# A change to a kernel

A Trainium2 kernel in raw Bass. Each change is traced through the code before it is run; then its result is given, and at the end why.

## The inputs

From the reference program:

~~~python
D_MODEL = 2048
BATCH = 1
SEQ = 256
DEPTH = 1
D_MIX = D_MODEL
HEAD_DIM = 128
ATT_HEADS = (D_MIX // 2) // HEAD_DIM
D_ATT = ATT_HEADS * HEAD_DIM
D_RNN = D_MIX - D_ATT
RNN_BLOCKS = 8
RNN_BLOCK = D_RNN // RNN_BLOCKS
CONV_WIDTH = 4
LRU_C = 8.0
Q_BLOCK = 128
COL_Q = 0
COL_K = COL_Q + D_ATT
COL_V = COL_K + D_ATT
COL_F = COL_V + D_ATT
COL_RX = COL_F + ATT_HEADS
COL_RG = COL_RX + D_RNN
D_IN_PROJ = COL_RG + D_RNN
N_GROUPS = 4
EXPERTS_PER_GROUP = 8
N_EXPERTS = N_GROUPS * EXPERTS_PER_GROUP
TOP_K_INNER = 2
D_EXPERT = D_MODEL // 8
D_PLE = 256
FORGET_BIAS_INIT = 2.0
EPS = 1e-6
N_HEADS_DIFF = 6
N_HEADS_MOBA = 4
N_HEADS_DIL = 6
N_SELF_HEADS = N_HEADS_DIFF + N_HEADS_MOBA + N_HEADS_DIL
W_DIFF = N_HEADS_DIFF * HEAD_DIM
W_MOBA = N_HEADS_MOBA * HEAD_DIM
W_DIL = N_HEADS_DIL * HEAD_DIM
MIX_WIDTH = W_DIFF + W_MOBA + W_DIL
DIFF_QK_DIM = HEAD_DIM // 2
MOBA_BLOCK = 256
MOBA_TOPK = 3
MOBA_Q_CHUNK = 64
DIL_PAIRS = ((128, 1), (512, 4), (2048, 16))
N_MEM = 256
def setup_inputs(seed=0):
    out = dict(first_inputs(seed))
    for name, value in second_inputs(seed + 1).items():
        if name != "x":
            out[name + "_2"] = value
    return out
def setup_inputs(seed=0):
    import zlib
    import numpy as np
    out = dict(_drawn_inputs(seed))
    spreads = {}
    factors = {'mix_norm': 3.053,
     'q_norm': 5.334,
     'k_norm': 5.74,
     'b_rec_gate': 8.0,
     'b_in_gate': 8.0,
     'ple_norm': 8.0,
     'g_mix_2': 3.879,
     'diff_lambda_2': 5.557,
     'diff_subln_2': 6.719,
     'g_cross_2': 8.0,
     'g_mem_2': 8.0,
     'g_ffn_2': 4.649,
     'conv_b_2': 31.081,
     'g_final_2': 7.756}
    for name, (base, spread) in spreads.items():
        noise = np.random.default_rng([zlib.crc32(name.encode()), seed]).standard_normal(out[name].shape)
        drawn = base * np.exp(spread * noise) if base else spread * noise
        out[name] = __import__('jax').numpy.asarray(drawn.astype(out[name].dtype))
    for name, factor in factors.items():
        out[name] = (out[name] * factor).astype(out[name].dtype)
    return out
~~~

## The kernel

This version passes the check below. Parts that the changes do not touch are left out, as marked.

~~~python
import math
from contextlib import ExitStack
import numpy as np
import concourse.bass as bass
from concourse import mybir
F32 = mybir.dt.float32
F32R = mybir.dt.float32r
BF16 = mybir.dt.bfloat16
I32 = mybir.dt.int32
ALU = mybir.AluOpType
ACT = mybir.ActivationFunctionType
AX_X = mybir.AxisListType.X
P = 128
S = 256
TT = S // P
D = 2048
KT = D // P
HEADS1 = 8
RNN_T = 8
N_GROUPS, PER_GROUP = 4, 8
N_EXPERTS = N_GROUPS * PER_GROUP
D_EXPERT = 256
D_PLE = 256
N_DIFF, N_MOBA, N_DIL = 6, 4, 6
# ... lines 25 to 34 left out
SLOTS = 64
PAIRS = N_EXPERTS // 2
# ... lines 37 to 54 left out
END2 = tuple(sum(8 if b[0] == VAL else 4 for b in BLOCKS2[:i + 1]) for i in range(len(BLOCKS2)))
FIRST2 = 7
# ... lines 57 to 62 stand in the diff
NORM2 = 8
V_GAIN = 0
# ... lines 65 to 70 left out
DIFF_SCALE = 64 ** -0.5
HEAD_SCALE = 128 ** -0.5
class Count:
    def __init__(self):
        self.n, self.i, self.per, self.end = 0, None, 0, 0
    def enter(self, i, per, start=0):
        self.i, self.per, self.first, self.start = i, per, self.n, start
# ... lines 78 to 80 left out
    def at(self, k=0, div=1, mul=1):
        v = (self.n + k) // div * mul
        if self.i is None:
            return v
        assert self.per % div == 0
        turn = self.per // div * mul
        return self.i * turn + (v - self.start * turn)
def program(nc, I, out):
    ctx = ExitStack()
    with ctx:
        def sb(name, shape, dt=F32):
            return ctx.enter_context(nc.sbuf_tensor(name, shape, dt))
        def sem(name):
            return ctx.enter_context(nc.semaphore(name))
        h = sb("h", [P, TT, D])
        vec = sb("vec", [P, N_VEC])
        ident = sb("ident", [P, P])
        mean = sb("mean", [P, P])
# ... lines 99 to 104 stand in the diff
        sp8 = sb("sp8", [P, RNN_T])
        lru_t = sb("lru_t", [P, 6, RNN_T])
        qg = sb("qg", [P, 2])
        pick = sb("pick", [P, 16])
        stat = sb("stat", [P, 2, 4])
# ... lines 110 to 112 left out
        def at(name, kb, shape, dt=F32):
            off = int(kb * 1024)
            assert off + (2 if dt == BF16 else 4) * int(np.prod(shape[1:])) <= size, (name, off, shape, size)
            return nc.alloc_sbuf_tensor_at(name, shape, dt, offset=base + off)
# ... lines 117 to 121 left out
        xh, xl = xhl[:, 0, :, :], xhl[:, 1, :, :]
        xg = at("xg", 64, [P, 2, KT, 2 * P])
        xT = at("xT", 64, [P, KT, S])
        ring_size = 96 * 1024
        base, size = base + ring_size, size - ring_size
        hs = at("hs", 0, [P, TT, D])
# ... lines 128 to 171 left out
        key = at("key", 20, [P, TT, N_EXPERTS])
        desc = at("desc", 20.5, [P, TT, N_EXPERTS])
        desc4 = at("desc4", 21, [P, TT, N_GROUPS])
        g_sh = at("g_sh", 21.25, [P, TT, N_GROUPS])
        g_e = at("g_e", 21.5, [P, TT, N_GROUPS])
# ... lines 177 to 188 stand in the diff
        tri = at("tri", 23, [P, P])
        iota = at("iota", 90.75, [P, SLOTS])
        G = at("G", 23, [P, TT, N_EXPERTS * SLOTS], BF16)
        GT = at("GT", 31, [P, 2, S], F32R)
        taken = at("taken", 22.625, [P, TT, N_EXPERTS], BF16)
        pos = at("pos", 91, [P, TT, N_EXPERTS])
# ... lines 195 to 204 left out
        sg = at("sg", 69, [P, 2, 256])
        hid = at("hid", 71, [P, 2, 256])
        hid_t = at("hid_t", 16, [P, 2, P])
        ov_w = at("ov_w", 49, [P, KT, 256])
        phl = at("phl", 33, [P, 2, KT, S], F32R)
        ph, pl = phl[:, 0, :, :], phl[:, 1, :, :]
        upb = at("upb", 73, [P, TT, D])
        pT = at("pT", 24, [P, 2, S])
        pT_h = at("pT_h", 26, [P, 2, S], F32R)
        pT_l = at("pT_l", 28, [P, 2, S], F32R)
        gate = at("gate", 65, [P, 2, 1024])
        qk2 = at("qk2", 0, [P, 32, S])
        v2 = at("v2", 32, [P, TT, N_SELF * P])
        bias = at("bias", 48, [P, N_SELF, S])
        mem = at("mem", 64, [P, TT, D])
# ... lines 220 to 246 left out
        tp = [ctx.enter_context(nc.psum_tensor(f"tp{b}", [P, 512], F32)) for b in range(2)]
        ps = [ctx.enter_context(nc.psum_tensor(f"ps{b}", [P, 512], F32)) for b in range(2)]
# ... lines 249 to 254 left out
        chunk_used = sem("chunk_used")
        acc_free = [sem(f"acc_free{b}") for b in range(2)]
        act_step, dve_step = sem("act_step"), sem("dve_step")
        x_in = [sem(f"x_in{i}") for i in range(4)]
        vec_in, ident_in = sem("vec_in"), sem("ident_in")
# ... lines 260 to 266 stand in the diff
        f_split, f_done, f_z, f_y, f_abs, c_ready = (sem(n) for n in
                                                     ("f_split", "f_done", "f_z", "f_y", "f_abs", "c_ready"))
# ... lines 269 to 275 left out
        pt_mm, pt_copy, o_mm, o_hi, o_lo = sem("pt_mm"), sem("pt_copy"), sem("o_mm"), sem("o_hi"), sem("o_lo")
        o_sq = sem("o_sq")
# ... lines 278 to 288 stand in the diff
        w_ready, y_hi, y_ready = sem("w_ready"), sem("y_hi"), sem("y_ready")
        ov_list, ov_in, ov_pe, ov_act, ov_dve = (sem(n) for n in ("ov_list", "ov_in", "ov_pe", "ov_act", "ov_dve"))
        p_in, pT_ready, gate_ready = sem("p_in"), sem("pT_ready"), sem("gate_ready")
        half_done = sem("half_done")
# ... lines 293 to 304 left out
        def _(sp):
            n = Count()
            def load(pieces):
                r = n.n % RING
                if n.n >= RING:
                    sp.wait_ge(chunk_used, n.at(1 - RING))
# ... lines 311 to 328 left out
            for c in range(RING):
                if c < 4:
                    for t in range(TT):
                        sp.dma_start(h[:, t, c * 512:(c + 1) * 512],
                                     I["x"][0, t * P:(t + 1) * P, c * 512:(c + 1) * 512]).then_inc(x_in[c], 16)
# ... lines 334 to 446 left out
        def _(pool):
            pool.dma_start(ident[:, :], I["ident"]).then_inc(ident_in, 16)
            pool.dma_start(vec[:, :], I["vec"]).then_inc(vec_in, 16)
            pool.wait_ge(n_tp, 3)
            pool.dma_start(lamv[:, :, :], I["diff_lambda_2"].broadcast_to((P, 4, 64))).then_inc(lam_in, 16)
            pool.dma_start(tab[:, :], I["rel_bias_table_2"]).then_inc(small_in, 16)
            pool.dma_start(onehot[:, :], I["onehot"]).then_inc(small_in, 16)
            pool.dma_start(addend[:, :], I["addend"]).then_inc(small_in, 16)
            pool.dma_start(iscale[:, :], I["iscale"]).then_inc(small_in, 16)
            pool.wait_ge(b_f, 1)
            pool.dma_start(frev_d, frev[:, :]).then_inc(b_out, 16)
            pool.dma_start(w_rec[:, :, :], I["w_rec_gate"][0].rearrange("n i j -> i n j")).then_inc(gates_in, 16)
            pool.dma_start(w_ing[:, :, :], I["w_in_gate"][0].rearrange("n i j -> i n j")).then_inc(gates_in, 16)
            pool.wait_ge(consts, 1)
            pool.dma_start(f_raw[:, 0:KT * 8], I["w_f"]).then_inc(late_in, 16)
            pool.dma_start(negsel[:, :, :], I["negsel"]).then_inc(late_in, 16)
            pool.dma_start(causal[:, :], I["causal"]).then_inc(late_in, 16)
            pool.wait_ge(gate_mm, RNN_T)
            pool.memset(rt_raw[:, KT * N_ROUTER:], 0.0).then_inc(rt_pad, 1)
            pool.dma_start(rt_raw[:, 0:KT * N_ROUTER], I["w_router"]).then_inc(rt_in, 16)
            pool.wait_ge(b_out, 16)
            pool.dma_start(skew_d, frev_d.rearrange("u (a m) -> u a m", a=1).broadcast_to((N_SELF, P, 384))).then_inc(b_rows, 16)
            pool.wait_ge(o_lo, HEADS1)
            pool.wait_ge(rnn_lo, 2)
            pool.dma_start(pT[:, :, :], I["pT"]).then_inc(p_in, 16)
            pool.dma_start(desc[:, :, :], I["desc"]).then_inc(moe_in, 16)
# ... lines 473 to 489 stand in the diff
            pool.wait_ge(a_lo, FF_T // 2)
            pool.wait_ge(a_hi, FF_T // 2)
            pool.dma_start(gfin[:, :], I["g_final_2"].rearrange("(a n) -> a n", a=1).broadcast_to((P, D))).then_inc(gf_in, 16)
# ... lines 493 to 525 left out
        def pair_cols(g):
            return slice(g * P, g * P + P)
# ... lines 528 to 536 stand in the diff
            norms = Count()
            spreads = Count()
            def three(o, wh, wl, ah_, al_, first, last, weights_stationary):
# ... lines 540 to 565 left out
            def feature_chunk(o, ahl, c):
# ... lines 567 to 570 left out
                mm.then_inc(chunk_used, 1)
# ... lines 572 to 578 left out
            def wide_features(ahl, before, first=0):
# ... lines 580 to 592 left out
                for c, w in ahead:
                    half(w, c, 1).then_inc(chunk_used, 1)
# ... lines 595 to 617 left out
            def tokens(operand, chunks=KT // 2, before=None):
                o = take()
                for c in range(chunks):
                    if before:
                        before(c)
                    token_chunk(o, operand, c, chunks)
            def current(k):
                return xh[:, k, :], xl[:, k, :]
            def norm_step(src, k, g):
                if 8 * k + g >= 2:
                    pe.wait_ge(n_lo, 8 * k + g - 1)
                for j in range(2):
                    f = slice((2 * g + j) * P, (2 * g + j + 1) * P)
                    for t in range(TT):
                        mm = pe.transpose(tp[g % 2][:, j * S + t * P:j * S + t * P + P], src[:, t, f], ident[:, :])
                mm.then_inc(n_tp, 1)
# ... lines 634 to 643 left out
            def leading(src, there=lambda g: None, rows=True, idle=0, there_after=None, made=0, begin=0):
                k = norms.n
                norms.n += 1
                def before(c):
                    now = made + 2 * (c - begin)
                    for g in range(now, now + 2) if made <= now < 8 else ():
                        there(g)
                        norm_step(src, k, g)
                    if c == 0:
                        run_in(idle)
                        if there_after:
                            there_after()
                    pe.wait_ge(n_lo, 8 * k + c + 1)
                    if c == 7 and rows:
                        spread_rows()
                return before
            def beside(src, there):
                k = norms.n
                norms.n += 1
                def before(c):
# ... lines 664 to 666 left out
            def added_before(ago=4):
                at_block = bl.n
                def there(g):
                    if g % 2 == 0:
                        q = at_block - ago + g // 2
                        pe.wait_ge(acc_free[q % 2], q // 2 + 1)
                return there
            def scored(a, s, operands, scores_extra=None):
                A = AT[a]
# ... lines 676 to 689 left out
            def turned(a, u):
                A = AT[a]
# ... lines 692 to 699 left out
            def valued(a, u, v):
                A = AT[a]
# ... lines 702 to 714 left out
            def attend(a, operands, values, scores_extra=None, fill=lambda s, half: None, ready=lambda s, half: None):
                N = AT[a]["units"]
# ... lines 717 to 796 left out
            def mix1(k):
                if k < HEADS1:
                    return o1[:, 0, k, :], o1[:, 1, k, :]
                return rnn_h[:, k - HEADS1, :], rnn_l[:, k - HEADS1, :]
            def mix1_ready(c):
                if c < HEADS1 // 2:
# ... lines 803 to 812 stand in the diff
                    before(k // 2)
                w = slice(k * N_ROUTER, k * N_ROUTER + P)
                mm = three(ps[0][:, 0:S], rt_hi[:, w], rt_lo[:, w], xh[:, k, :], xl[:, k, :], k == 0, k == KT - 1, True)
            mm.then_inc(rt_mm, 1)
            pe.wait_ge(rt_copy, 1)
# ... lines 818 to 826 stand in the diff
            pe.matmul(ps[0][:, 32:64], tri_b[:, :], taken[:, 1, :], start=False, stop=True, skip_group_check=True)
# ... lines 828 to 841 stand in the diff
                o = use()
# ... lines 843 to 849 left out
            def scatter(g, k):
# ... lines 851 to 855 left out
                pe.matmul(o[:, :], GT[:, g % 2, q], yl[:, cs], start=False, stop=True, skip_group_check=True).then_inc(t_done, 1)
            def transpose(g):
                pe.wait_ge(hid_ready, g + 1)
# ... lines 859 to 866 left out
            def weights():
                o = use()
                for g in range(PAIRS):
                    for m in range(3 * TT):
                        mm = pe.matmul(o[:, 2 * g:2 * g + 2], G[:, m % TT, pair_cols(g)], c3[:, m // TT, m % TT, 2 * g:2 * g + 2],
                                       start=m == 0, stop=m == 3 * TT - 1, skip_group_check=True)
                mm.then_inc(t_done, 1)
            def gate_up(g, c):
# ... lines 875 to 890 stand in the diff
            def down(g, j):
                step = STEPS * g + 4 + j
                s0 = GROUP[step % STEP]
                if j == 0:
                    pe.wait_ge(hid_lo, g + 1)
# ... lines 896 to 901 left out
                for c in range(2):
                    for b in range(2):
                        for e in range(2):
                            r = slice(64 * e, 64 * e + 64)
                            n5 = slice(b * 512, b * 512 + 512)
                            mm = pe.matmul(acc[c][r, n5], hid_t[:, j, r], mw[:, s0 + 2 * e + c, n5], start=j == 0, stop=j == 1,
                                           skip_group_check=True)
                mm.then_inc(w_used, 1)
# ... lines 910 to 915 stand in the diff
                if g < PAIRS - 2:
# ... lines 917 to 919 left out
            for g in range(PAIRS):
# ... lines 921 to 936 left out
            with pe.If(count > 0):
                pe.wait_ge(y_ready, 2 * PAIRS)
                after_steps(pe)
                for k in range(KT // 2):
                    if k >= 2:
                        pe.wait_ge(ov_act, k - 1)
# ... lines 943 to 949 left out
                pe.wait_ge(ov_act, KT // 2)
# ... lines 951 to 973 left out
            def last_scatter(k):
                pe.wait_ge(y_ready, 2 * (PAIRS - 1) + (1 if k < 4 else 2))
# ... lines 976 to 1080 left out
            made = Count()
# ... lines 1082 to 1109 left out
        def _(act):
# ... lines 1111 to 1114 left out
            norms, rows = Count(), Count()
# ... lines 1116 to 1123 left out
            def consume(k):
                for _ in range(k):
                    split(AHEAD)
                    n.n += 1
            def own(ins):
                ins.then_inc(act_step, 1)
                steps.n += 1
# ... lines 1131 to 1140 left out
            def norm_part(hi, g):
                k = norms.n
                act.wait_ge(n_tp, 8 * k + g + 1)
                for j in range(2):
                    kt = 2 * g + j
                    o = act.activation(hi[:, kt, :], tp[g % 2][:, j * S:(j + 1) * S], ACT.Copy,
                                       scale=col(V_GAIN + k * KT + kt))
                o.then_inc(n_hi, 1)
# ... lines 1149 to 1161 left out
            def exps(a, s):
                A = AT[a]
                sneg, e, _ = A["t"]
# ... lines 1165 to 1175 left out
            def copied(a, u):
                A = AT[a]
# ... lines 1178 to 1183 left out
            def attend(a, outputs, beside):
                N = AT[a]["units"]
# ... lines 1186 to 1261 left out
            act.activation(z_y[:, :], z_n[:, :], ACT.Exp, scale=-1.0).then_inc(f_y, 1)
            act.wait_ge(ms_mm, 1)
            act.activation(inv[:, :], ps[0][0:8, :], ACT.Sqrt, bias=eps[0:8, 0:1]).then_inc(ms_root, 1)
            consume(1)
            act.wait_ge(inv_ready, 1)
            act.activation(inv_h[:, :], inv[:, :], ACT.Copy).then_inc(inv_hi, 1)
            consume(11)
            bl.n += 2
            def out1(u):
                act.wait_ge(o_mm, u + 1)
                act.activation(o1[:, 0, u, :], bank(AT[0], "outs", u)[:, 0:S], ACT.Copy).then_inc(o_hi, 1)
# ... lines 1273 to 1283 left out
            act.activation(rnn_h[:, 0:6, :], gel[:, 0:6, :], ACT.Copy).then_inc(rnn_hi, 1)
            gelu(slice(6, 8), 1)
            act.wait_ge(rnn_ready, 2)
            act.activation(rnn_h[:, 6:8, :], gel[:, 6:8, :], ACT.Copy).then_inc(rnn_hi, 1)
            consume(8)
            act.wait_ge(rt_in, 16)
            act.wait_ge(rt_pad, 1)
            act.activation(rt_hi[:, :], rt_raw[:, :], ACT.Copy).then_inc(rt_e, 1)
# ... lines 1292 to 1311 stand in the diff
                               ACT.Copy).then_inc(acc_free[bl.n % 2], 1)
                bl.n += 1
# ... lines 1314 to 1322 left out
            tu = Count()
            def quad_slots(q):
# ... lines 1325 to 1333 stand in the diff
                act.wait_ge(w_used, STEPS * (g + 1))
                for b in range(2):
# ... lines 1336 to 1351 stand in the diff
                if g < PAIRS - 2:
                    gathered(g // 2 + 1, g % 2 * 4 + q)
                tu.n += 1 if g else 0
            for g in range(PAIRS):
                if g:
                    evict(g - 1)
                moved(g, 0)
                moved(g, 1)
# ... lines 1360 to 1366 stand in the diff
                transposed(g)
                moved(g, 3)
                if g % 2 and g // 2 + 2 < PAIRS // 2:
                    quad_slots(g // 2 + 2)
            n.end = N_CHUNKS
            count = act.value_load(over_i[0:1, 0:1], min_val=0, max_val=MAX_OVER)
            act.wait_ge(w_used, STEPS * PAIRS - STEP + 2)
            split(0)
            split(1)
            evict(PAIRS - 1)
            with act.If(count > 0):
# ... lines 1378 to 1385 stand in the diff
                    act.wait_ge(ov_dve, i * OV_DVE + OV_DVE)
            split(2)
            split(3)
            for b in range(4):
                if b == 0:
                    lead(h, hs[:, 0, :], lambda: act.wait_ge(last_added, 8), ph)
                    act.wait_ge(n_inv, rows.n)
# ... lines 1393 to 1399 left out
                act.wait_ge(chunk_used, n.n)
                act.wait_ge(acc_free[b % 2], bl.n // 2)
                for t in range(TT):
                    o = act.activation(gate[:, b % 2, t * 512:(t + 1) * 512], acc[bl.n % 2][:, t * 512:(t + 1) * 512], ACT.Sigmoid,
                                       scale=rstd2[:, (rows.n - 1) % 2, t:t + 1])
# ... lines 1405 to 1414 left out
            def out2(u):
                q, k = tiles2(u)
                act.wait_ge(o_mm, HEADS1 + u + 1)
                if u < N_DIFF:
                    act.wait_ge(o_lo, HEADS1 + u + 1)
                    act.activation(qk2[:, k, :], qk2[:, q, :], ACT.Square).then_inc(o_sq, 1)
                else:
                    act.activation(qkr[:, k, :], bank(AT[1], "outs", u)[:, 0:S], ACT.Copy).then_inc(o_hi, 1)
            def beside_heads(s, half):
# ... lines 1424 to 1429 left out
                if half == 0 and 1 <= g <= N_DIFF // 2:
                    act.wait_ge(qk_ready, 8 + g)
                    act.activation(qkr[:, N_DIFF + 2 * g - 2:N_DIFF + 2 * g, :], qk2[:, 2 * g - 2:2 * g, :], ACT.Copy).then_inc(rnn_hi, 1)
# ... lines 1433 to 1500 left out
        def _(dve):
# ... lines 1502 to 1505 left out
            norms, rows, spreads = Count(), Count(), Count()
# ... lines 1507 to 1513 left out
            def consume(k):
                for _ in range(k):
                    split(AHEAD)
                    n.n += 1
            def own(ins):
                ins.then_inc(dve_step, 1)
                steps.n += 1
            def mine():
                dve.wait_ge(dve_step, steps.at())
# ... lines 1523 to 1559 left out
            def norm_part(hi, lo, g):
                k = norms.n
                dve.wait_ge(n_hi, 8 * k + g + 1)
                for j in range(2):
                    kt = 2 * g + j
                    o = dve.scalar_tensor_tensor(lo[:, kt, :], tp[g % 2][:, j * S:(j + 1) * S],
                                                 col(V_GAIN + k * KT + kt), hi[:, kt, :], ALU.mult, ALU.subtract)
                o.then_inc(n_lo, 1)
# ... lines 1568 to 1579 left out
            def add_block(cols):
                b = bl.n % 2
                dve.wait_ge(acc_free[1 - b], bl.at(1, 2))
                hh = h[:, :, cols]
# ... lines 1584 to 1603 left out
            def attend(a, bias_of, scale_of, outputs, fill=lambda s: None, late=False):
                A = AT[a]
                comps, N = A["comps"], A["units"]
                first = [sum(comps[:u]) for u in range(N)]
# ... lines 1608 to 1801 left out
            dve.tensor_tensor_scan(c_cum[0:8, :], z_1[:, :], z_f[:, :], 0.0, ALU.mult, ALU.add).then_inc(c_ready, 1)
# ... lines 1803 to 1806 left out
            dve.tensor_tensor(inv_l[:, :], inv[:, :], inv_h[:, :], ALU.subtract).then_inc(inv_lo, 1)
# ... lines 1808 to 1820 left out
            def out1(u):
                dve.wait_ge(o_hi, u + 1)
                dve.tensor_tensor(o1[:, 1, u, :], bank(AT[0], "outs", u)[:, 0:S], o1[:, 0, u, :], ALU.subtract).then_inc(o_lo, 1)
# ... lines 1824 to 1827 left out
            def low(tiles, part):
                dve.wait_ge(rnn_hi, part)
                dve.tensor_tensor(rnn_l[:, tiles, :], gel[:, tiles, :], rnn_h[:, tiles, :], ALU.subtract).then_inc(rnn_lo, 1)
# ... lines 1831 to 1843 left out
            low(slice(0, 6), 1)
# ... lines 1845 to 1851 stand in the diff
                if b == 2:
                    dve.wait_ge(rt_e, 2)
# ... lines 1854 to 1876 stand in the diff
            dve.wait_ge(rt_read, 1)
            def per(k, like):
                return r_s[:, k, :].unsqueeze(2).to_broadcast(like)
# ... lines 1880 to 1892 left out
            dve.tensor_tensor(g_sh[:, :, :], gl, per(0, [P, TT, N_GROUPS]), ALU.subtract).then_inc(rt_read, 1)
# ... lines 1894 to 1903 left out
            first_max(oh1[:, :, :], 2, em[:, :, :], key[:, :, :], desc[:, :, :], N_EXPERTS)
            own(dve.scalar_tensor_tensor(em[:, :, :], oh1[:, :, :], -3e38, em[:, :, :], ALU.mult, ALU.add))
            mine()
            first_max(oh2[:, :, :], 4, em[:, :, :], key[:, :, :], desc[:, :, :], N_EXPERTS)
            dve.tensor_tensor(r_s[:, 6, :], r_s[:, 4, :], r_s[:, 2, :], ALU.subtract).then_inc(rt_read, 1)
# ... lines 1909 to 1914 stand in the diff
            mine()
# ... lines 1916 to 1921 left out
            own(dve.tensor_tensor(comb[:, :, :], oh1[:, :, :], per(10, [P, TT, N_EXPERTS]), ALU.mult))
# ... lines 1923 to 1953 stand in the diff
            mine()
            own(dve.tensor_tensor_scan(over[:, 2, :], over[:, 3, :], over[:, 1, :], 0.0, ALU.mult, ALU.add))
# ... lines 1956 to 1965 left out
            own(dve.tensor_tensor(over_eq[:, :, :], over_eq[:, :, :], iota[:, 0:N_EXPERTS].unsqueeze(1).to_broadcast(wide), ALU.mult))
            mine()
            own(dve.tensor_reduce(over_f[:, 1:MAX_OVER + 2], over_eq[:, :, :], AX_X, ALU.add))
            mine()
# ... lines 1970 to 1984 stand in the diff
                mine()
                dve.sem_inc(t_read[b], 1)
                dve.sem_inc(w_ready, 1)
                tu.n += 1
            def evict(g):
                for b in range(2):
                    dve.wait_ge(y_hi, 2 * g + b + 1)
                    cs = slice(b * 1024, (b + 1) * 1024)
                    dve.scalar_tensor_tensor(yl[:, cs], acc[b][:, :], w_slot[:, g:g + 1], yh[:, cs], ALU.mult,
                                             ALU.subtract).then_inc(y_ready, 1)
# ... lines 1995 to 2001 left out
            for g in range(PAIRS):
                if g:
                    evict(g - 1)
# ... lines 2005 to 2011 stand in the diff
                tu.n += 1
                moved(g, 3)
            n.end = N_CHUNKS
# ... lines 2015 to 2019 left out
            with dve.If(count > 0):
                after_steps(dve)
                with dve.Fori(0, count) as i:
                    ex = dve.value_load(over_i[0:1, bass.ds(i + 1, 1)], min_val=0, max_val=N_EXPERTS - 1)
                    dve.wait_ge(ov_pe, i * OV_PE + (OV_X + 2))
                    dve.wait_ge(ov_act, i * OV_ACT + (OV_X + 1))
                    dve.tensor_tensor(hid.rearrange("p a b -> p (a b)"), sg.rearrange("p a b -> p (a b)"), ps[1][:, :],
                                      ALU.mult).then_inc(ov_dve, 1)
                    for k in range(8):
                        dve.wait_ge(ov_pe, i * OV_PE + (OV_X + 3 + k))
                        hh = h[:, k % 2, k // 2 * 512:k // 2 * 512 + 512]
                        dve.scalar_tensor_tensor(hh, acc[0][:, k % 2 * 512:k % 2 * 512 + 512], combo[:, k % 2, bass.ds(ex, 1)], hh,
                                                 ALU.mult, ALU.add).then_inc(ov_dve, 1)
                    dve.wait_ge(ov_dve, i * OV_DVE + OV_DVE)
            def last_adds(first):
                for k in range(first, first + 2):
                    dve.wait_ge(last_done, k + 1)
                    hh = h[:, k % 2, k // 2 * 512:k // 2 * 512 + 512]
                    dve.tensor_tensor(hh, last_sum[k], hh, ALU.add).then_inc(last_added, 1)
# ... lines 2039 to 2050 left out
            def ple_block(cols, b):
# ... lines 2052 to 2070 left out
                hh = h[:, :, cols]
# ... lines 2072 to 2087 left out
            def projected():
                kind, t, _, _ = BLOCKS2[ev.n]
# ... lines 2090 to 2259 left out
def _constants():
# ... lines 2261 to 2274 left out
    scale = np.array([DIFF_SCALE] * N_DIFF + [HEAD_SCALE] * (N_MOBA + N_DIL), np.float64)
# ... lines 2276 to 2290 left out
def kernel(**inputs):
# ... lines 2292 to 2305 left out
    def rows(x):
# ... lines 2307 to 2319 left out
~~~

## The check

Each version is built for the chip and then run in the instruction-level simulator with its race detector on. The run must end, and the outputs must be finite and agree with the reference within bounds. A version can fail by a data race, a semaphore race, a deadlock, NaN or inf, wrong values, a read of memory that it has not written, or a refusal by the build. The simulator fills memory that was never written with NaN and refuses most reads of bytes that still belong to an earlier tile. The race detector takes semaphore waits and drains, with what follows from them, as order. Queue order serves between TensorE's matmuls and transposes, except in the row-tile case below; on another engine it does not order a compute instruction's write after an earlier compute instruction's read, whatever the distance. It also counts as data races, when nothing orders them, two engines on one PSUM bank and 32-partition quadrant, reads included; two matmuls from different row tiles of one tiling mode into one bank and quadrant; and two Pool instructions in which different Q7 cores both read or both write the same 16 partitions, the cores being counted from each operand's start partition. A wait on an engine's compute instruction covers its earlier compute instructions. Most reads of SBUF or PSUM bytes last written under another tensor's name are refused, padding included.

## Change 1, to the kernel above

~~~diff
--- before.py
+++ after.py
@@ -57,6 +57,7 @@
 FILL2 = (6, 6, 6, 6, 6, 6, 5, 5, 7, 7, 4, 4, 4, 4, 5, 2, 2, 2)
 LAG2 = 3
 MADE2 = 6
+MADE1 = 6
 TURN3 = (3, 4, 5, 6)
 SCORES2 = {0: 0, 2: 1, 4: 4, 6: 7, 8: 9, 10: 12, 12: 14, 14: 16}
 VALUES2 = {0: 2, 4: 5, 6: 10, 12: 17}
@@ -99,6 +100,7 @@
         eps = sb("eps", [P, 1])
         warm = sb("warm", [P, 1])
         lam = sb("lam", [P, 8])
+        gain_q = sb("gain_q", [P, KT])
         ss = sb("ss", [P, TT])
         rms = sb("rms", [P, TT])
         rstd2 = sb("rstd2", [P, 2, TT])
@@ -177,12 +179,10 @@
         g_oh = at("g_oh", 21.75, [P, TT, N_GROUPS])
         g_key = at("g_key", 22, [P, TT, N_GROUPS])
         r_s = at("r_s", 22.25, [P, 12, TT])
-        xs = at("xs", 33, [P, TT, KT, P])
         x_lo = at("x_lo", 33, [P, TT, KT, P], F32R)
         x_hi = at("x_hi", 49, [P, TT, KT, P], F32R)
         g_quad = at("g_quad", 65, [P, 2, TT, 2 * P], F32R)
         ident_r = at("ident_r", 89, [P, P], F32R)
-        g_row = at("g_row", 82, [P, D])
         ident_b = at("ident_b", 90, [P, P], BF16)
         ones_b = at("ones_b", 90.25, [P, P], BF16)
         tri_b = at("tri_b", 90.5, [P, P], BF16)
@@ -260,7 +260,7 @@
         small_in, lam_in, gates_in, late_in = sem("small_in"), sem("lam_in"), sem("gates_in"), sem("late_in")
         consts = sem("consts")
         n_ss0, n_ss1, n_rms = sem("n_ss0"), sem("n_ss1"), sem("n_rms")
-        n_inv, n_diag, n_rows = sem("n_inv"), sem("n_diag"), sem("n_rows")
+        n_inv, n_diag = sem("n_inv"), sem("n_diag")
         n_tp, n_hi, n_lo = sem("n_tp"), sem("n_hi"), sem("n_lo")
         n_spread = sem("n_spread")
         lam_y, lam_dot, lam_e = sem("lam_y"), sem("lam_dot"), sem("lam_e")
@@ -278,11 +278,10 @@
         rt_in, rt_split, rt_mm, rt_copy, rt_tp, rt_read, rt_e = (sem(n) for n in
                                                                  ("rt_in", "rt_split", "rt_mm", "rt_copy", "rt_tp", "rt_read", "rt_e"))
         silu_ready, hid_ready, hid_lo = sem("silu_ready"), sem("hid_ready"), sem("hid_lo")
-        moe_in, xs_ready, xh_ready, xl_ready, quad_ready = (sem(n) for n in (
-            "moe_in", "xs_ready", "xh_ready", "xl_ready", "quad_ready"))
+        moe_in, xh_ready, xl_ready, quad_ready = (sem(n) for n in ("moe_in", "xh_ready", "xl_ready", "quad_ready"))
         taken_ready, rank_mm, slots_ready = sem("taken_ready"), sem("rank_mm"), sem("slots_ready")
         t_done = sem("t_done")
-        t_read = [sem(f"t_read{b}") for b in range(2)]
+        t_read = [sem(f"t_read{b}") for b in range(3)]
         last_done, last_added = sem("last_done"), sem("last_added")
         w_in_g = [sem(f"w_in_g{r}") for r in range(STEP)]
         w_used = sem("w_used")
@@ -473,17 +472,14 @@
             pool.dma_start(desc4[:, :, :], I["desc4"]).then_inc(moe_in, 16)
             pool.dma_start(tri[:, :], I["tri"]).then_inc(moe_in, 16)
             pool.dma_start(iota[:, :], I["iota"]).then_inc(moe_in, 16)
-            pool.dma_start(g_row[:, :], I["ffn_norm"].broadcast_to((P, D))).then_inc(moe_in, 16)
-            pool.wait_ge(moe_in, 80)
-            for t in range(TT):
-                pool.wait_ge(n_rows, t + 1)
-                pool.tensor_tensor(xs[:, t, :, :].rearrange("p k q -> p q k"), hs[:, t, :].rearrange("p (q k) -> p q k", k=KT),
-                                   g_row.rearrange("p (q k) -> p q k", k=KT), ALU.mult).then_inc(xs_ready, 1)
+            pool.dma_start(gain_q[:, :], I["ffn_norm"].rearrange("a (p k) -> (a p) k", k=KT)).then_inc(moe_in, 16)
             pool.wait_ge(b_rows, 16)
             pool.wait_ge(acc_free[0], PLE_END[0])
             pool.wait_ge(acc_free[1], PLE_END[1])
             diagonals = bass.AP(tensor=skew_d.tensor, offset=P - 1, ap=[[383, P], [P * 384, N_SELF], [1, S]])
+            pool.wait_ge(half_done, 2)
             pool.dma_start(bias[:, :, :], diagonals).then_inc(b_in, 16)
+            pool.wait_ge(o_mm, HEADS1 + 1)
             for t in range(TT):
                 pool.dma_start(mem[:, t, :], I["mem_2"][0, t * P:(t + 1) * P, :]).then_inc(mem_in, 16)
             pool.wait_ge(af_ready, FF_T // 2)
@@ -528,9 +524,12 @@
         x_k = [x_hi, x_lo]
         USES = 8 * PAIRS + 4 * (PAIRS - 2) + PAIRS + 1
         last_sum = [tp[0][:, :], tp[1][:, :], ps[0][:, :], ps[1][:, :], acc[1][:, 0:512], acc[1][:, 512:1024], ps[0][:, :], ps[1][:, :]]
+        slots_tp = [tp[0], tp[1], ps[1]]
+        def read_times(b, uses):
+            return (uses + 2 - b) // 3
         def after_steps(dve_or_act):
-            for b in range(2):
-                dve_or_act.wait_ge(t_read[b], (USES + 1 - b) // 2)
+            for b in range(3):
+                dve_or_act.wait_ge(t_read[b], read_times(b, USES))
         @block.tensor
         def _(pe):
             n, bl = Count(), Count()
@@ -803,10 +802,16 @@
                     pe.wait_ge(o_lo, 2 * c + 2)
                 else:
                     pe.wait_ge(rnn_lo, 1 if c < KT // 2 - 1 else 2)
+            added1 = added_before(0)
+            def beside_mix(c):
+                if c < MADE1:
+                    added1(c)
+                    norm_step(h, norms.n, c)
             tokens(mix1, before=mix1_ready)
-            for _ in range(3):
-                tokens(mix1)
-            before = leading(h, added_before(), rows=False)
+            tokens(mix1)
+            tokens(mix1)
+            tokens(mix1, before=beside_mix)
+            before = leading(h, added1, rows=False, made=MADE1, begin=4)
             pe.wait_ge(rt_split, 1)
             for k in range(KT):
                 if k % 2 == 0:
@@ -818,9 +823,11 @@
             for t in range(TT):
                 mm = pe.transpose(ps[1][:, t * P:t * P + P], lgT[:, t * P:t * P + P], ident[:, :])
             mm.then_inc(rt_tp, 1)
+            def embedding(k):
+                return pT_h[:, k, :], pT_l[:, k, :]
             pe.wait_ge(pT_ready, 1)
-            for _ in range(4):
-                tokens(lambda k: (pT_h[:, k, :], pT_l[:, k, :]), 1)
+            tokens(embedding, 1)
+            tokens(embedding, 1)
             pe.wait_ge(taken_ready, 1)
             pe.matmul(ps[0][:, 0:32], tri_b[:, :], taken[:, 0, :], start=True, stop=True, skip_group_check=True)
             pe.matmul(ps[0][:, 32:64], ones_b[:, :], taken[:, 0, :], start=True, stop=False, skip_group_check=True)
@@ -828,14 +835,16 @@
             pe.matmul(ps[0][:, 64:96], ones_b[:, :], taken[:, 0, :], start=True, stop=False, skip_group_check=True)
             pe.matmul(ps[0][:, 64:96], ones_b[:, :], taken[:, 1, :], start=False, stop=True,
                       skip_group_check=True).then_inc(rank_mm, 1)
+            tokens(embedding, 1)
+            tokens(embedding, 1)
             tu = Count()
             gathered = []
             def use():
-                b = tu.n % 2
-                if tu.n >= 2:
-                    pe.wait_ge(t_read[b], tu.n // 2)
+                b = tu.n % 3
+                if tu.n >= 3:
+                    pe.wait_ge(t_read[b], tu.n // 3)
                 tu.n += 1
-                return tp[b]
+                return slots_tp[b]
             def gather(q, k):
                 if k == 0:
                     pe.wait_ge(quad_ready, q + 1)
@@ -875,16 +884,16 @@
                 step = STEPS * g + c
                 s0 = GROUP[step % STEP]
                 if c == 0:
-                    for b in range(2):
-                        pe.wait_ge(t_read[b], (gathered[g // 2] + 1 - b) // 2)
-                    if g >= 2:
-                        pe.wait_ge(hid_ready, g - 1)
+                    for b in range(3):
+                        pe.wait_ge(t_read[b], read_times(b, gathered[g // 2]))
+                    if g:
+                        pe.wait_ge(hid_ready, g)
                 pe.wait_ge(w_in_g[step % STEP], w_landed(step))
                 for k in range(4):
                     for e in range(2):
                         r = slice(64 * e, 64 * e + 64)
                         x_e = xg[:, g // 2 % 2, 4 * c + k, g % 2 * P + 64 * e:g % 2 * P + 64 * e + 64]
-                        mm = pe.matmul(ps[g % 2][r, :].rearrange("p (a n) -> p a n", a=2), x_e,
+                        mm = pe.matmul(ps[0][r, :].rearrange("p (a n) -> p a n", a=2), x_e,
                                        mw[:, s0 + 2 * e:s0 + 2 * e + 2, k * 256:(k + 1) * 256], start=c == 0 and k == 0,
                                        stop=c == 3 and k == 3, skip_group_check=True)
                 mm.then_inc(w_used, 1)
@@ -910,6 +919,7 @@
             pe.wait_ge(xl_ready, TT)
             for k in range(8):
                 gather(0, k)
+            pe.wait_ge(slots_ready, 2)
             def move(g, q):
                 if g:
                     scatter(g - 1, 2 * q)
@@ -1292,20 +1302,23 @@
             consume(8)
             act.wait_ge(p_in, 16)
             act.activation(pT_h[:, :, :], pT[:, :, :], ACT.Copy).then_inc(rt_e, 1)
-            consume(16)
+            consume(8)
+            for g in range(MADE1):
+                consume(1)
+                norm_part(xh, g)
+            consume(8 - MADE1)
             bl.n += 4
-            norm_part(xh, 0)
-            norm_part(xh, 1)
+            for g in range(MADE1, KT // 2):
+                norm_part(xh, g)
+            norms.n += 1
             h_done()
             norm_rows(h, hs[:, 0, :])
-            for g in range(2, KT // 2):
-                norm_part(xh, g)
-            norms.n += 1
-            for t in range(TT):
-                act.wait_ge(xs_ready, t + 1)
-                act.activation(x_hi[:, t, :, :], xs[:, t, :, :], ACT.Copy).then_inc(xh_ready, 1)
             act.wait_ge(rt_mm, 1)
             act.activation(lgT[:, :], ps[0][:, 0:S], ACT.Copy).then_inc(rt_copy, 1)
+            act.wait_ge(n_inv, rows.n)
+            for t in range(TT):
+                act.activation(x_hi[:, t, :, :], h[:, t, :].rearrange("p (q k) -> p k q", k=KT), ACT.Copy,
+                               scale=rstd2[:, 1, t:t + 1]).then_inc(xh_ready, 1)
             def embedded(b):
                 act.wait_ge(chunk_used, n.n + 1)
                 act.activation(upb[:, :, b * 512:(b + 1) * 512], acc[bl.n % 2][:, :].rearrange("p (t n) -> p t n", t=TT),
@@ -1325,9 +1338,11 @@
                 act.activation(g_quad[:, q % 2, :, :], G[:, :, q * 2 * P:(q + 1) * 2 * P], ACT.Copy).then_inc(quad_ready, 1)
             def gathered(q, k):
                 act.wait_ge(t_done, tu.n + 1)
-                b = tu.n % 2
-                act.activation(xg[:, q % 2, 2 * k:2 * k + 2, :].rearrange("p a b -> p (a b)"), tp[b][:, :],
-                               ACT.Copy).then_inc(t_read[b], 1)
+                b = tu.n % 3
+                for j in range(2):
+                    o = act.activation(xg[:, q % 2, 2 * k + j, :], slots_tp[b][:, j * 2 * P:(j + 1) * 2 * P], ACT.Copy,
+                                       scale=gain_q[:, 2 * k + j:2 * k + j + 1])
+                o.then_inc(t_read[b], 1)
                 tu.n += 1
             def evict(g):
                 act.wait_ge(w_ready, 1)
@@ -1336,16 +1351,18 @@
                     act.activation(yh[:, b * 1024:(b + 1) * 1024], acc[b][:, :], ACT.Copy,
                                    scale=w_slot[:, g:g + 1]).then_inc(y_hi, 1)
             def transposed(g):
-                b = tu.n % 2
+                b = tu.n % 3
                 act.wait_ge(t_done, tu.n + 1)
-                act.activation(hid_t[:, :, :].rearrange("p a b -> p (a b)"), tp[b][:, 0:S], ACT.Copy).then_inc(hid_lo, 1)
-                act.activation(GT[:, g % 2, :], tp[b][:, S:2 * S], ACT.Copy).then_inc(t_read[b], 1)
+                act.activation(hid_t[:, :, :].rearrange("p a b -> p (a b)"), slots_tp[b][:, 0:S], ACT.Copy).then_inc(hid_lo, 1)
+                act.activation(GT[:, g % 2, :], slots_tp[b][:, S:2 * S], ACT.Copy).then_inc(t_read[b], 1)
                 tu.n += 1
             act.wait_ge(slots_ready, 1)
             quad_slots(0)
             quad_slots(1)
+            act.wait_ge(moe_in, 80)
             for k in range(8):
                 gathered(0, k)
+            act.wait_ge(slots_ready, 2)
             act.wait_ge(ov_list, 1)
             def moved(g, q):
                 tu.n += 1 if g else 0
@@ -1360,7 +1377,7 @@
                 act.wait_ge(w_used, STEPS * g + 4)
                 if g >= 2:
                     act.wait_ge(hid_ready, g - 1)
-                act.activation(sg[:, g % 2, :], ps[g % 2][:, 0:256], ACT.Silu).then_inc(silu_ready, 1)
+                act.activation(sg[:, g % 2, :], ps[0][:, 0:256], ACT.Silu).then_inc(silu_ready, 1)
                 moved(g, 2)
                 if g == 0:
                     tu.n += 1
@@ -1378,8 +1395,10 @@
                 after_steps(act)
                 for k in range(KT // 2):
                     act.wait_ge(ov_pe, k + 1)
-                    act.activation(xT[:, 2 * k:2 * k + 2, :].rearrange("p a b -> p (a b)"), tp[k % 2][:, :],
-                                   ACT.Copy).then_inc(ov_act, 1)
+                    for j in range(2):
+                        o = act.activation(xT[:, 2 * k + j, :], tp[k % 2][:, j * S:(j + 1) * S], ACT.Copy,
+                                           scale=gain_q[:, 2 * k + j:2 * k + j + 1])
+                    o.then_inc(ov_act, 1)
                 with act.Fori(0, count) as i:
                     act.wait_ge(ov_pe, i * OV_PE + (OV_X + 1))
                     act.activation(sg.rearrange("p a b -> p (a b)"), ps[0][:, :], ACT.Silu).then_inc(ov_act, 1)
@@ -1845,7 +1864,13 @@
             gated(slice(6, 8), 2)
             low(slice(6, 8), 2)
             for b in range(4):
-                consume(8)
+                if b < 3:
+                    consume(8)
+                else:
+                    for g in range(MADE1):
+                        consume(1)
+                        norm_part(xh, xl, g)
+                    consume(8 - MADE1)
                 if b == 1:
                     dve.wait_ge(rt_e, 1)
                     dve.tensor_tensor(rt_lo[:, :], rt_raw[:, :], rt_hi[:, :], ALU.subtract).then_inc(rt_split, 1)
@@ -1854,23 +1879,16 @@
                     dve.tensor_tensor(pT_l[:, :, :], pT[:, :, :], pT_h[:, :, :], ALU.subtract).then_inc(pT_ready, 1)
                 dve.wait_ge(chunk_used, n.n)
                 add_block(slice(b * 512, b * 512 + 512))
-            norm_part(xh, xl, 0)
-            norm_part(xh, xl, 1)
+            for g in range(MADE1, KT // 2):
+                norm_part(xh, xl, g)
+            norms.n += 1
             h_done()
             norm_rows(h, hs[:, 1, :], spread=False)
-            dve.wait_ge(n_inv, rows.n)
-            for t in range(TT):
-                dve.tensor_scalar(hs[:, t, :], h[:, t, :], rstd2[:, 1, t:t + 1], None, ALU.mult).then_inc(n_rows, 1)
-            for g in range(2, KT // 2):
-                norm_part(xh, xl, g)
-            norms.n += 1
             dve.wait_ge(moe_in, 80)
             own(dve.memset(ones_b[:, :], 1.0))
             own(dve.tensor_copy(ident_b[:, :], ident[:, :]))
             own(dve.tensor_copy(tri_b[:, :], tri[:, :]))
-            for t in range(TT):
-                dve.wait_ge(xh_ready, t + 1)
-                dve.tensor_tensor(x_lo[:, t, :, :], xs[:, t, :, :], x_hi[:, t, :, :], ALU.subtract).then_inc(xl_ready, 1)
+            dve.wait_ge(n_inv, rows.n)
             dve.wait_ge(rt_tp, 1)
             lg_ps = ps[1][:, 0:S].rearrange("p (t n) -> p t n", t=TT)[:, :, 0:N_ROUTER]
             dve.tensor_tensor(lg[:, :, :], lg_ps, by_token(1, N_ROUTER), ALU.mult).then_inc(rt_read, 1)
@@ -1909,6 +1927,25 @@
             own(dve.tensor_tensor(taken[:, :, :], oh1[:, :, :], oh2[:, :, :], ALU.add))
             mine()
             dve.sem_inc(taken_ready, 1)
+            def slot_columns(first, end):
+                for t in range(TT):
+                    like = [P, end - first, SLOTS]
+                    own(dve.tensor_tensor(G[:, t, first * SLOTS:end * SLOTS].rearrange("p (e s) -> p e s", s=SLOTS),
+                                          pos[:, t, first:end].unsqueeze(2).to_broadcast(like),
+                                          iota[:, :].unsqueeze(1).to_broadcast(like), ALU.is_equal))
+            dve.wait_ge(rank_mm, 1)
+            rank = ps[0][:, 0:64].rearrange("p (t e) -> p t e", t=TT)
+            own(dve.scalar_tensor_tensor(pos[:, :, :], rank, 1.0, taken[:, :, :], ALU.add, ALU.mult))
+            mine()
+            own(dve.tensor_scalar(pos[:, :, :], pos[:, :, :], -1.0, None, ALU.add))
+            mine()
+            slot_columns(0, 8)
+            mine()
+            dve.sem_inc(slots_ready, 1)
+            for t in range(TT):
+                dve.wait_ge(xh_ready, t + 1)
+                dve.scalar_tensor_tensor(x_lo[:, t, :, :], h[:, t, :].rearrange("p (q k) -> p k q", k=KT), rstd2[:, 1, t:t + 1],
+                                         x_hi[:, t, :, :], ALU.mult, ALU.subtract).then_inc(xl_ready, 1)
             dve.wait_ge(rt_e, 4)
             own(dve.tensor_reduce(r_s[:, 8, :], g_e[:, :, :], AX_X, ALU.add))
             own(dve.tensor_scalar(r_s[:, 9, :], r_s[:, 7, :], 1.0, None, ALU.add))
@@ -1923,31 +1960,22 @@
             own(dve.tensor_tensor(key[:, :, :], oh2[:, :, :], per(11, [P, TT, N_EXPERTS]), ALU.mult))
             mine()
             own(dve.tensor_tensor(comb[:, :, :], comb[:, :, :], key[:, :, :], ALU.add))
-            mine()
-            consume(4)
-            dve.wait_ge(chunk_used, n.n)
-            bl.n += 4
-            dve.wait_ge(rank_mm, 1)
-            rank = ps[0][:, 0:64].rearrange("p (t e) -> p t e", t=TT)
-            own(dve.scalar_tensor_tensor(pos[:, :, :], rank, 1.0, taken[:, :, :], ALU.add, ALU.mult))
             own(dve.tensor_scalar(combo[:, :, :], rank, float(SLOTS), None, ALU.is_ge))
             own(dve.tensor_copy(over[:, 0, :], ps[0][:, 64:96]))
             mine()
-            own(dve.tensor_scalar(pos[:, :, :], pos[:, :, :], -1.0, None, ALU.add))
             own(dve.tensor_tensor(combo[:, :, :], combo[:, :, :], comb[:, :, :], ALU.mult))
             own(dve.tensor_copy(c3[:, 0, :, :], comb[:, :, :]))
             mine()
-            for t in range(TT):
-                own(dve.tensor_tensor(G[:, t, :].rearrange("p (e s) -> p e s", e=N_EXPERTS),
-                                      pos[:, t, :].unsqueeze(2).to_broadcast([P, N_EXPERTS, SLOTS]),
-                                      iota[:, :].unsqueeze(1).to_broadcast([P, N_EXPERTS, SLOTS]), ALU.is_equal))
             own(dve.tensor_tensor(c_rest[:, :, :], comb[:, :, :], c3[:, 0, :, :], ALU.subtract))
             mine()
             own(dve.tensor_copy(c3[:, 1, :, :], c_rest[:, :, :]))
             mine()
             own(dve.tensor_tensor(c3[:, 2, :, :], c_rest[:, :, :], c3[:, 1, :, :], ALU.subtract))
+            slot_columns(8, N_EXPERTS)
             mine()
             dve.sem_inc(slots_ready, 1)
+            consume(4)
+            bl.n += 4
             own(dve.tensor_copy(ident_r[:, :], ident[:, :]))
             own(dve.tensor_scalar(over[:, 1, :], over[:, 0, :], float(SLOTS), None, ALU.is_gt))
             own(dve.memset(over[:, 3, :], 1.0))
@@ -1970,15 +1998,15 @@
             dve.tensor_copy(over_i[:, :], over_f[:, :]).then_inc(ov_list, 1)
             tu = Count()
             def scattered(k):
-                b = tu.n % 2
+                b = tu.n % 3
                 dve.wait_ge(t_done, tu.n + 1)
                 hh = h[:, k % 2, k // 2 * 512:k // 2 * 512 + 512]
-                dve.tensor_tensor(hh, tp[b][:, :], hh, ALU.add).then_inc(t_read[b], 1)
+                dve.tensor_tensor(hh, slots_tp[b][:, :], hh, ALU.add).then_inc(t_read[b], 1)
                 tu.n += 1
             def slot_weights():
-                b = tu.n % 2
+                b = tu.n % 3
                 dve.wait_ge(t_done, tu.n + 1)
-                o = tp[b][:, 0:2 * PAIRS].rearrange("p (g q) -> p g q", q=2)
+                o = slots_tp[b][:, 0:2 * PAIRS].rearrange("p (g q) -> p g q", q=2)
                 for q in range(2):
                     r = slice(q * SLOTS, (q + 1) * SLOTS)
                     own(dve.tensor_copy(w_slot[r, :].unsqueeze(2), o[r, :, q:q + 1]))
@@ -2005,7 +2033,7 @@
                 moved(g, 0)
                 moved(g, 1)
                 dve.wait_ge(silu_ready, g + 1)
-                dve.tensor_tensor(hid[:, g % 2, :], sg[:, g % 2, :], ps[g % 2][:, 256:512], ALU.mult).then_inc(hid_ready, 1)
+                dve.tensor_tensor(hid[:, g % 2, :], sg[:, g % 2, :], ps[0][:, 256:512], ALU.mult).then_inc(hid_ready, 1)
                 moved(g, 2)
                 if g == 0:
                     slot_weights()
~~~

### Trace

1. The hunks in order.
 - MADE1 = 6 is added.
 - gain_q [P, KT] is added (64 bytes per partition); xs and g_row go.
 - n_rows and xs_ready go; t_read grows to three semaphores.
 - Pool: the g_row load and the two xs multiplies become a gain_q load. `half_done` and `o_mm` waits are added before the bias and mem loads.
 - slots_tp = [tp0, tp1, ps1], with read_times for the counts.
 - PE: norm steps 0 to 5 run beside the fourth mix block. The embedding is split, two calls before the rank matmuls and two after `rank_mm`. use() goes modulo 3, gate_up always writes ps[0], and a `slots_ready` 2 wait is added.
 - ACT: norm parts are spread over chunks, x_hi comes from h with scale rstd2, gathered scales by gain_q, and silu reads ps[0].
 - DVE: norm parts are spread, x_lo comes from h directly, slot_columns(0, 8) comes early and slot_columns(8, 32) late, consume(4) moves after them and its `chunk_used` wait goes.

2. Norm steps beside the fourth mix block. added_before(0) captures at_block = bl.n before the four blocks, so g = 0, 2, 4 wait for blocks 0, 1, 2 and g = 6 for block 3. beside_mix makes g = 0..5 at c = 0..5. leading(made=6, begin=4) gives now = 6 at c = 4 only, which makes g = 6 and 7; at c = 0..3 now is -2..4 and at c = 5..7 now is 8 or more. At c = 4 the operand wait is n_lo 8k+5, already made. norm_step reads norms.n before leading() increments it, so both use one k. ACT and DVE run consume(1), norm_part six times, then consume(2), then g = 6 and 7. The counts agree. Where xhl lies against o1 and rnn_h is in left-out lines.

3. gain_q and the layout. Does the split scaling give the same numbers? x_hi takes h rearranged "p (q k) -> p k q", so plane k, column q is feature 16q+k. After the gather the partition is q, and gain_q[q, k] = ffn_norm[16q+k] by "a (p k) -> (a p) k". gathered covers planes 2k and 2k+1 with 256 columns each, using gain_q column 2k+j. This is consistent, and the overflow path scales the same way. moe_in collects desc, desc4, tri, iota and gain_q: 5 x 16 = 80. `act.wait_ge(moe_in, 80)` stands before the first gathered.

4. Three slot banks. For use n, bank n % 3 has had n // 3 earlier uses, which is the waited value. read_times(b, U) = (U+2-b)//3; for U = 8 it gives 3, 3, 2, which matches n = 0,3,6 / 1,4,7 / 2,5. Is ps[1] free at its first slot use? DVE's logit read of ps[1] comes before `dve.sem_inc(taken_ready, 1)`, and PE waits taken_ready before any gather. ACT and DVE both increment t_read, but the next use of a bank is issued only after the previous read was counted, so those increments are ordered.

5. ps[0] alone for gate_up. At g = 1, c = 0, PE waits hid_ready 1, which DVE raises after its read of ps[0][:, 256:512]; DVE itself waited silu_ready. So both readers are done. At g = 0 the readers of ps[0] are the rank uses (pos, combo, over). All finish before the second slots_ready increment, and `pe.wait_ge(slots_ready, 2)` comes before the loop.

6. The early G columns. quad_slots(0) and (1) read columns 0..511, which are experts 0..7 at 64 slots each; slots_ready 1 covers exactly these. Which other tensors hold those bytes? G is at 23, [P, 2, 2048] bf16. Token tile t = 0 occupies 23..27 KiB and t = 1 occupies 27..31. slot_columns(0, 8) writes 1 KiB of each: 23..24 and 27..28. tri at 23 was read by a DVE copy counted with own, and `mine()` waits precede the write. pT is at 24..26, pT_h at 26..28 and pT_l at 28..30. pT_h is [P, 2, S] F32R, 1 KiB per k, so pT_h[:, 1, :] lies at exactly 27..28 KiB. It overlaps G[:, 1, 0:512].

7. Who still reads pT_h then? PE after the change:
 `tokens(embedding, 1)` twice, wait taken_ready, rank matmuls with `.then_inc(rank_mm, 1)`, then
 `tokens(embedding, 1)` twice more.
 embedding(k) returns `pT_h[:, k, :], pT_l[:, k, :]`, and one chunk covers both k, as the two planes of pT show. The third and fourth calls therefore read 26..30 KiB after rank_mm.

8. What orders DVE's write after those reads? DVE: `dve.wait_ge(rank_mm, 1)`, two pos instructions with mine(), then slot_columns(0, 8). rank_mm covers only the PE work up to the last rank matmul, so only the first two embedding calls. The removed text held `consume(4)` and `dve.wait_ge(chunk_used, n.n)` before any G write, which covered all four embedding chunks. The new consume(4) comes after both slot_columns calls, and no `chunk_used` wait remains. mine() waits only for DVE's own steps.

9. Could something hold the write back indirectly? Between taken_ready and slot_columns(0, 8) DVE waits for nothing but rank_mm and its own dve_step. In the other direction, the late embeddings need acc_free from ACT and their weight chunk; a chunk dependence on DVE's consume is in left-out lines. If they did wait for that consume, the read would come after the overwrite and would meet G's bytes in place of pT_h, also a failure. The earlier kernel ran all four calls before PE's taken_ready wait, while DVE's consume(4) came after its taken_ready increment. Since that kernel passes, the four chunks were ready without that consume. So PE's reads and DVE's write run side by side, unordered.

10. The second part. slot_columns(8, 32) writes 24..27 and 28..31, over pT_h[:, 0, :] and pT_l. Before it DVE waits xh_ready 2 and rt_e 4. The xh_ready increments precede the embedded calls that follow in ACT's text, and the place of the rt_e increments is in left-out lines. This may or may not be another overlap; step 8 does not need it.

11. Remaining places. x_lo reads h and rstd2 after the n_inv wait and x_hi after xh_ready; x_lo at 33..49 and x_hi at 49..65 keep their addresses. PE's router matmuls read xh and xl, and ACT's `rt_mm` wait now precedes the x_hi writes; DVE's x_lo comes after rank_mm, which follows the same matmuls. bias at 48..64 overlies x_lo and x_hi; the new `half_done` 2 wait stands before its load, and that semaphore's increments are in left-out lines. hid_t, GT and g_quad keep their addresses.

12. Weighing. The fault of steps 6 to 8 stands on printed offsets and on a removed wait: DVE writes G bytes at 27..28 KiB while TensorE's last two embedding blocks may still read pT_h there. It is met just after the rank matmuls on any schedule, and the race detector has no semaphore to order the pair. The forecast is a data race in SBUF, with a stale-tile read the alternative should a hidden wait put the read last.

Verdict before the run: it fails with a data race (chance of passing: 5 in 100).

### Result

The version failed with a data race.

~~~text
RaceCondition: Single-core race (core 0)
WRITE(G_120) without proper synchronization with prior op READ(pT_h_141) which is PE instruction #1946, but this WRITE is only synchronized with PE instructions through #1938.
Prior Instruction I-4137 :  PE Matmult out=[dt.float32@acc0_set:[[1024, 128], [1, 512]]] in=[dt.float32r@wlo_50_set+2560:[[8192, 128], [1, 512]], dt.float32r@pT_h_141_set+256:[[512, 128], [1, 128]]] start_tensor_calc=False stop_tensor_calc=False tile_size=(128, 128) tile_position=(0, 0) 
Current Instruction I-15024 : DVE TensorTensor out=[dt.bfloat16@G_120_set+2048:[[4096, 128], [1, 512]]] in=[dt.float32@pos_123_set+32:[[64, 128], [1, 8], [0, 64]], dt.float32@iota_119_set:[[64, 128], [0, 8], [1, 64]]] op=AluOpType.is_equal  update:S[dve_step]++1
~~~

## Trying a fix

Steps 6 to 8 found it: `pT_h_141_set+256` is `pT_h[:, 1, :]`, read by PE #1946, `G_120_set+2048` the early `G[:, 1, 0:512]`; `rank_mm` covers only #1938. DVE must wait for the fourth embedding chunk before `slot_columns(0, 8)`, which also covers `slot_columns(8, N_EXPERTS)`.

~~~diff
--- before.py
+++ after.py
@@ -1940,4 +1940,5 @@
             own(dve.tensor_scalar(pos[:, :, :], pos[:, :, :], -1.0, None, ALU.add))
             mine()
+            dve.wait_ge(chunk_used, n.n + 4)
             slot_columns(0, 8)
             mine()
~~~

DVE has not yet run `consume(4)`, so `n.n + 4` is the count after the fourth embedding, the value the removed wait had. Both G writes then follow every pT_h and pT_l read. A deadlock is unlikely: those chunks were ready without that consume, and ACT's freeing of the accumulators likely needs nothing later from DVE. The main risk is a fault hidden further on, such as the new `o_mm` wait before the mem load or the third slot bank. Chance of passing: 77 in 100.

The patched version passed the check.

The run confirms that `dve.wait_ge(chunk_used, n.n + 4)` ends the race without a deadlock in the simulator; the patched version was not run on a chip. It cures the fault by real order and keeps the split, but gives up overlapping the early G write with the last two embeddings. "DVE must wait" is too strong: offsets for `pT_h` and `pT_l` clear of G's would also do, if those bytes were free.

## Why change 1 failed

The message and the stated check give the deciding rule: an access is ordered after another engine's only by a wait or drain that covers the earlier one, directly or through a chain of them. Before the change all four embedding calls preceded `rank_mm`, so that wait alone would have ordered the pair.

A chip would be at risk too: the Trainium skill's architecture page calls unsynced concurrent access to the same memory a real hazard. The embedding could multiply G's bytes there; this was not run on a chip.

The trace in hindsight. Steps 6 to 8 decided it. Step 9's inference from the earlier order of calls does not follow: DVE's old `consume(4)` came before its `rank_mm` wait, so by the printed lines the four calls could have waited for that consume without a deadlock. The try took over its conclusion, that PE needs no later DVE `consume(4)`. That conclusion holds: the reported race and the pass of the patched version, whose wait would otherwise have deadlocked, both agree.

Step 10's doubt, `slot_columns(8, N_EXPERTS)` over `pT_h[:, 0, :]` and `pT_l`, is not settled by the message, which names the early columns. In the patched version the same wait stands before both calls, so that write is ordered too, whether or not it raced before. Steps 2 and 11 leaned on left-out lines for where `xhl` lies and for `half_done`; the patched version met no fault there in the simulator.

To carry over. When an engine's accesses are moved behind the semaphore that releases another engine's write, or a wait such as `chunk_used` is dropped, compare the bytes that those accesses still touch with the bytes of that write. Where they overlap, some other wait or drain must order the two. The same holds for any tensors placed at overlapping fixed offsets, as `G` and `pT_h` are here.
